# A change to a kernel

A Trainium2 kernel in raw Bass. Each change is traced through the code before it is run; then its result is given, and at the end why.

## The inputs

From the reference program:

~~~python
D_MODEL = 1024
BATCH = 1
SEQ = 2048
DEPTH = 1
DEC_BATCH = 1
DEC_SEQ = 32
PAST_LEN = 256
CHUNK = 64
N_META = 16
META_PAD = (-N_META) % CHUNK
HEAD_DIM = 64
A_HEADS = D_MODEL // 128
A_KV_HEADS = A_HEADS // 4
A_GROUP = A_HEADS // A_KV_HEADS
WINDOW = 128
WIN_CHUNKS = WINDOW // CHUNK
B_HEADS = D_MODEL // 256
SB_BLOCK = 128
C_HEADS = D_MODEL // 256
C_DK = HEAD_DIM
C_DV = HEAD_DIM
CONV_W = 4
GDN_CHUNK = 64
D_A = A_HEADS * HEAD_DIM
D_KV_A = A_KV_HEADS * HEAD_DIM
D_B = B_HEADS * HEAD_DIM
D_C = C_HEADS * C_DV
D_MIX = D_A + D_B + D_C
C_CONV = C_HEADS * (2 * C_DK + C_DV)
N_IN = D_A + 2 * D_KV_A + 3 * D_B + C_CONV + 2 * C_HEADS + D_MIX
RMS_EPS = 1e-6
NEG = -1e30
kernel_name = "hybrid_stream_swa_sb_gdn_step"
_drawn_inputs = setup_inputs
def setup_inputs(seed: int = 0) -> dict:
    key = jax.random.key(seed)
    ks = jax.random.split(key, 20)
    f32 = jnp.float32
    win_rows = min(WINDOW, PAST_LEN)
    nrm = lambda k, shape, scale: scale * jax.random.normal(k, shape, f32)
    dt = jnp.exp(jax.random.uniform(ks[15], (DEPTH, C_HEADS), f32, math.log(1e-3), math.log(1e-1)))
    return {
        'x_prompt': nrm(ks[0], (BATCH, SEQ, D_MODEL), 1.0),
        'x_sample': nrm(ks[1], (DEC_BATCH, DEC_SEQ, D_MODEL), 1.0),
        'cache_a_k': nrm(ks[2], (DEPTH, DEC_BATCH, win_rows, A_KV_HEADS, HEAD_DIM), 1.0),
        'cache_a_v': nrm(ks[3], (DEPTH, DEC_BATCH, win_rows, A_KV_HEADS, HEAD_DIM), 1.0),
        'cache_b_k': nrm(ks[4], (DEPTH, DEC_BATCH, PAST_LEN, B_HEADS, HEAD_DIM), 1.0),
        'cache_b_v': nrm(ks[5], (DEPTH, DEC_BATCH, PAST_LEN, B_HEADS, HEAD_DIM), 1.0),
        'state_c_conv': nrm(ks[6], (DEPTH, DEC_BATCH, CONV_W - 1, C_CONV), 1.0),
        'state_c_ssm': nrm(ks[7], (DEPTH, DEC_BATCH, C_HEADS, C_DK, C_DV), 0.1),
        'meta_tokens': nrm(ks[8], (N_META, D_MODEL), 1.0),
        'norm_pre': 1.0 + nrm(ks[9], (DEPTH, D_MODEL), 0.02),
        'norm_post': 1.0 + nrm(ks[10], (DEPTH, D_MODEL), 0.02),
        'w_in': nrm(ks[11], (DEPTH, D_MODEL, N_IN), D_MODEL ** -0.5),
        'w_out': nrm(ks[12], (DEPTH, D_MIX, D_MODEL), D_MIX ** -0.5),
        'sinks_a': nrm(ks[13], (DEPTH, A_HEADS), 0.5),
        'conv_c': nrm(ks[14], (DEPTH, CONV_W, C_CONV), CONV_W ** -0.5),
        'a_log_c': jnp.log(jax.random.uniform(ks[16], (DEPTH, C_HEADS), f32, 1.0, 16.0)),
        'dt_bias_c': dt + jnp.log(-jnp.expm1(-dt)),
        'onorm_c': 1.0 + nrm(ks[17], (DEPTH, C_DV), 0.02),
    }
def setup_inputs(seed=0):
    import zlib
    import numpy as np
    out = dict(_drawn_inputs(seed))
    spreads = {}
    factors = {}
    for name, (base, spread) in spreads.items():
        noise = np.random.default_rng([zlib.crc32(name.encode()), seed]).standard_normal(out[name].shape)
        drawn = base * np.exp(spread * noise) if base else spread * noise
        out[name] = __import__('jax').numpy.asarray(drawn.astype(out[name].dtype))
    for name, factor in factors.items():
        out[name] = (out[name] * factor).astype(out[name].dtype)
    return out
~~~

## The kernel

This version passes the check below. Parts that the changes do not touch are left out, as marked.

~~~python
from contextlib import ExitStack
import numpy as np
import concourse.bass as bass
from concourse import mybir
F32 = mybir.dt.float32
F32R = mybir.dt.float32r
BF16 = mybir.dt.bfloat16
ALU = mybir.AluOpType
ACT = mybir.ActivationFunctionType
AX = mybir.AxisListType
P = 128
D = 1024
# ... lines 13 to 19 left out
TILES = -(-(SROW + NSAMP) // P)
T = TILES * P
# ... lines 22 to 32 left out
BLOCKS = [(512 * b, min(512, T - 512 * b)) for b in range(-(-T // 512))]
# ... lines 34 to 37 left out
CBLOCKS = [(CW * b, min(CW, T - CW * b)) for b in range(-(-T // CW))]
# ... lines 39 to 76 left out
def stream_layer(nc, io):
    top = ExitStack()
    with top:
        top.enter_context(nc.allow_non_contiguous_dma(reason="short vectors turned onto the partitions"))
# ... lines 81 to 84 left out
        def sb(name, shape, dt=F32, st=top):
            return st.enter_context(nc.sbuf_tensor(fresh(name), shape, dt))
# ... lines 87 to 92 left out
        base = sb("base", [P, KT // 2, T])
# ... lines 94 to 110 left out
        def rows_and_conv(cx, acc, side, begun):
# ... lines 112 to 120 left out
            with ExitStack() as st:
# ... lines 122 to 184 left out
                with nc.Block() as block:
                    @block.sync
                    def _(sp):
# ... lines 188 to 262 left out
                        for q in range(UNITS + NC + 1):
# ... lines 264 to 278 left out
                            if q == 10:
                                sp.wait_ge(zero_ready, 1)
                                for scratch, tiles in ((uT, 9), (sz, KT)):
                                    for c0, w in ((0, PAD), (SROW + NSAMP, T - SROW - NSAMP)):
# ... lines 283 to 759 left out
        def delta_net(cx, side, begun):
            with ExitStack() as st:
                used = [2 * KT * P]
                def carve(*shape):
                    size = int(np.prod(shape))
# ... lines 765 to 1188 left out
        def window_attention():
            with ExitStack() as st:
# ... lines 1191 to 1216 left out
                N = len(units)
# ... lines 1218 to 1229 left out
                with nc.Block() as block:
# ... lines 1231 to 1258 left out
                    def _(pe):
# ... lines 1260 to 1309 left out
                        for n in range(N + 3):
                            if n < N:
# ... lines 1312 to 1317 left out
                            if 2 <= n < N + 2:
# ... lines 1319 to 1325 left out
                    def _(act):
# ... lines 1327 to 1344 left out
                        for n in range(N + 2):
                            if n >= 2:
                                keep(n - 2)
                            if n < N:
# ... lines 1349 to 1356 left out
                                pool.tensor_tensor(dnew[new, :], dnew[new, :], vrow[new, LAST, bcols], ALU.subtract).then_inc(dnew_done, 1)
                                pool.wait_ge(dnew_done, 1)
                            pool.tensor_tensor(vrow[:, m, bcols], vprev[:, m, :], vrow[:, m, bcols], ALU.subtract).then_inc(diff_done, 1)
                        pool.memset(vprev[0:1, 0, :], 0.0).then_inc(first_zero, 1)
                        for n, (m, s) in enumerate(units):
                            if s == 0 and m >= 1:
                                value_differences(m - 1)
                            R, K = rows_of(m), keys(m)
                            pool.wait_ge(exp_done, AG * (n + 1))
                            pool.wait_ge(recip_ready, n + 1)
                            x = pr[0:R, n % 3, :, 0:K]
                            pool.tensor_tensor(x, x, rd[0:R, n % 3, :].unsqueeze(2).to_broadcast([R, AG, K]), ALU.mult).then_inc(normed, 1)
                    @block.vector
                    def _(dve):
                        dve.wait_ge(sink_in, 16)
                        for s in range(2):
                            pairs = lambda ap: ap.rearrange("p (j g) -> p j g", j=AKV)
                            of = pairs(sink[:, :])[:, :, 2 * s:2 * s + 2]
                            dve.tensor_scalar(pairs(nsink[:, s, :]), of, -1.0, None, ALU.mult).then_inc(nsink_ready, 1)
                            dve.tensor_copy(pairs(psink[:, s, :]), of).then_inc(nsink_ready, 1)
                        dve.wait_ge(nsink_ready, 4)
                        def bias(n):
                            m, s = units[n]
                            R, K = rows_of(m), keys(m)
                            dve.wait_ge(scores_ready, n + 1)
                            dve.tensor_reduce(mx[0:R, n % 3, :], b_sc[0:R, n % 2, :, 0:K], AX.X, ALU.max).then_inc(max_ready, 1)
                            dve.wait_ge(max_ready, n + 1)
                            if n >= 3:
                                dve.wait_ge(exp_done, AG * (n - 2))
                            dve.scalar_tensor_tensor(out=nm[0:R, n % 3, :], in0=mx[0:R, n % 3, :], scalar=-SCALE, in1=nsink[0:R, s],
                                                     op0=ALU.mult, op1=ALU.min).then_inc(bias_ready, 1)
                            dve.wait_ge(bias_ready, n + 1)
                            dve.tensor_tensor(se[0:R, n % 3, :], psink[0:R, s], nm[0:R, n % 3, :], ALU.add).then_inc(sink_biased, 1)
                        def norm(n):
                            m, s = units[n]
                            R, K = rows_of(m), keys(m)
                            dve.wait_ge(sink_exp, n + 1)
                            dve.wait_ge(exp_done, AG * (n + 1))
                            dve.tensor_tensor(den[0:R, n % 3, :], den[0:R, n % 3, :], se[0:R, n % 3, :], ALU.add).then_inc(den_ready, 1)
                            dve.wait_ge(den_ready, n + 1)
                            if n >= 3:
                                dve.wait_ge(normed, n - 2)
                            dve.reciprocal(rd[0:R, n % 3, :], den[0:R, n % 3, :]).then_inc(recip_ready, 1)
                        def keep(n):
                            m, s = units[n]
                            R = rows_of(m)
                            dve.wait_ge(pt_ready, n + 1)
                            if n >= 2:
                                dve.wait_ge(o_ready, n - 1)
                            part = key_tiles(m, 0)[-1][1]
                            if m == 0:
                                dve.memset(pt[:, n % 2, 1, :, :], 0.0).then_inc(pt_kept_dve, 1)
                            else:
                                dve.tensor_copy(pt[part, n % 2, 1, :, 0:R], b_pt[0:part.stop - part.start, 1, :, 0:R]).then_inc(pt_kept_dve, 1)
                        def keep_out(m):
                            dve.wait_ge(o_ready, 2 * m + 2)
                            q0, cnt = (SROW, NSAMP) if m == TILES else (m * P, SP0 if m == LAST else P)
                            dve.tensor_copy(reg[:, 0:AG, q0:q0 + cnt], b_o[:, m % 2, :, 0:cnt]).then_inc(o_kept, 1)
                        for n in range(N + 4):
                            if n < N:
                                bias(n)
                            if 2 <= n < N + 2:
                                keep(n - 2)
                            if 1 <= n <= N:
                                norm(n - 1)
                            if n == 1:
                                dve.wait_ge(turned, 1)
                                dve.tensor_copy(kcT[:, :], b_pt[:, 0, 0, :]).then_inc(kct_kept, 1)
                            if n >= 4 and n % 2:
                                keep_out((n - 4) // 2)
                        dve.wait_ge(krow_turned, 1)
                        dve.tensor_copy(krow[:, :, :], b_pt[:, 0, 0:2, :]).then_inc(krow_kept, 1)
        def stick_breaking():
            KC = 512
            TAIL = 12
            QS, KS = 0, 4
            with ExitStack() as st:
                kc = sb("kc", [P, 2, VBW], st=st)
                vc = sb("vc", [P, 2, VBW], st=st)
                kcT = sb("kcT", [P, 2, PAST], st=st)
# ... lines 1437 to 1443 stand in the diff
                b_o = pb("b_o", [P, 512], st)
                krow = sb("krow", [P, 2, 2 * VBW], st=st)
                b_k = pb("b_k", [P, 2 * VBW], st)
                spilled = [sem(f"spilled{b}", st) for b in range(NBLK)]
                qk_in = [sem(f"qk_in{b}", st) for b in range(NBLK)]
                names = ("cache_in turned kct_kept z_ready keep_ready one_ready prod_ready wt_ready wt_kept0 wt_kept1 "
                         "o_ready o_kept part_kept o_stored wo_in vend_ready vend_kept first_zero vc_done").split()
                (cache_in, turned, kct_kept, z_ready, keep_ready, one_ready, prod_ready, wt_ready, wt_kept0, wt_kept1,
                 o_ready, o_kept, part_kept, o_stored, wo_in, vend_ready, vend_kept, first_zero, vc_done) = (sem(n, st) for n in names)
                wt_kept = (wt_kept0, wt_kept1)
                steps = []
                for m in range(TILES + 1):
                    for a in range(2):
                        if m == TILES:
                            steps.append((m, a, 0, PAST + NSAMP, True, True))
                            continue
                        L = (m + 1) * P
                        for k0 in range((L - 1) // KC * KC, -1, -KC):
                            steps.append((m, a, k0, min(KC, L - k0), k0 + KC >= L, k0 == 0))
                N = len(steps)
                rowno = []
                for s_ in steps:
                    rowno.append((rowno[-1] if rowno else -1) + s_[4])
                row_end = [s + 1 for s, s_ in enumerate(steps) if s_[5]]
                HALF_ROW = (T + 1) // 2
# ... lines 1469 to 1475 stand in the diff
                for s in range(N):
                    lo, hi = columns(s)
                    prod_free.append(max([e + 1 for e in range(s) if rowno[e] != rowno[s] and columns(e)[0] < hi and lo < columns(e)[1]], default=0))
                GROUPS = -(-TILES // 2)
                krow_turned, krow_kept, krow_out = sem("krow_turned", st), sem("krow_kept", st), [sem(f"krow_out{i}", st) for i in range(2)]
                assert GROUPS <= TAIL
                def key_group(g):
                    return range(2 * g, min(2 * g + 2, TILES))
                def krow_transfers(parity, g):
                    return 16 * sum(len(b_key_stores(m)) for i in range(parity, g, 2) for m in key_group(i))
                def rows_of(m):
                    return NSAMP if m == TILES else P
                def key_tiles(s, hh):
                    m, a, k0, nk = steps[s][:4]
                    h = 2 * a + hh
                    d = slice(VAW + h * HD, VAW + (h + 1) * HD)
                    if m == TILES:
                        dc = slice(h * HD, (h + 1) * HD)
                        return [(vc[:, 0, dc], slice(0, P), 0), (vc[:, 1, dc], slice(0, P), P), (dnew[new, dc], new, PAST)]
                    return [(vrow[:, k0 // P + t, d], slice(0, P), t * P) for t in range(nk // P)]
                def keep_weights(eng, s, hh, copy):
                    eng.wait_ge(wt_ready, 2 * s + hh + 1)
                    if s >= 2:
                        eng.wait_ge(o_ready, s - 1)
                    R = rows_of(steps[s][0])
                    tiles_ = key_tiles(s, hh)
                    full = [t for t, x in enumerate(tiles_) if x[1].stop - x[1].start == P]
                    first = copy(wt[:, s % 2, hh, 0:len(full), 0:R], b_w[:, hh, 0:len(full), 0:R])
                    if len(full) == len(tiles_):
                        first.then_inc(wt_kept[hh], 1)
                    else:
                        first.then_inc(part_kept, 1)
                        copy(wt[new, s % 2, hh, len(full), 0:R], b_w[0:NSAMP, hh, len(full), 0:R]).then_inc(wt_kept[hh], 1)
                with nc.Block() as block:
                    @block.sync
                    def _(sp):
                        for name, dst in (("cache_b_k", kc), ("cache_b_v", vc)):
                            sp.dma_start(dst[:, :, :], io[name][0, 0].rearrange("(t p) h d -> p t (h d)", p=P)).then_inc(cache_in, 16)
                        vrows = io["cache_b_v"][0, 0].rearrange("t h d -> t (h d)")
                        sp.dma_start(vcprev[1:P, 0, :], vrows[0:P - 1, :]).then_inc(cache_in, 16)
                        sp.dma_start(vcprev[:, 1, :], vrows[P - 1:2 * P - 1, :]).then_inc(cache_in, 16)
                        for b in range(SWAPPED, NBLK):
                            c0, w = BLOCKS[b]
                            sp.dma_start(mix[0:4, :, c0:c0 + w].rearrange("k p t -> p k t"), reg[:, 0:4, c0:c0 + w]).then_inc(spilled[b], 16)
                            sp.dma_start(reg[:, KS:KS + 2, c0:c0 + w], uT[7:9, :, c0:c0 + w].rearrange("k p t -> p k t")).then_inc(qk_in[b], 16)
                            sp.wait_ge(spilled[b], 16)
                            sp.dma_start(reg[:, QS:QS + 2, c0:c0 + w], uT[5:7, :, c0:c0 + w].rearrange("k p t -> p k t")).then_inc(qk_in[b], 16)
                        wo = io["w_out"][0]
                        pieces = [(w_raw[j * CH:(j + 1) * CH, g, :], wo[(j * AG + g) * HD:(j * AG + g + 1) * HD, :])
                                  for g in range(AG) for j in range(AKV)]
                        pieces += [(w_raw[:, k, :], wo[k * P:(k + 1) * P, :]) for k in range(AG, KT)]
                        for g in range(GROUPS):
                            sp.wait_ge(krow_kept, g + 1)
                            for m in key_group(g):
                                for dst, part in b_key_stores(m):
                                    sp.dma_start(dst, krow[part, g % 2, (m % 2) * VBW:(m % 2 + 1) * VBW]).then_inc(krow_out[g % 2], 16)
                            for dst, src in pieces[len(pieces) * g // GROUPS:len(pieces) * (g + 1) // GROUPS]:
                                sp.dma_start(dst, src).then_inc(wo_in, 16)
                        for i in range(2):
                            sp.wait_ge(krow_out[i], krow_transfers(i, GROUPS))
                        sp.wait_ge(wo_in, 16 * len(pieces))
                    @block.tensor
                    def _(pe):
                        def scores(s):
                            m, a, k0, nk, first, last_ = steps[s]
                            R = rows_of(m)
                            if first and a == 0 and m % 4 == 0 and SWAPPED <= m // 4 < NBLK:
                                pe.wait_ge(qk_in[m // 4], 32)
                            if s >= 2:
                                pe.wait_ge(keep_ready, s - 1)
                            q0 = SROW if m == TILES else m * P
                            masks = [(nk - P, M_B)] if first else []
                            if m == TILES:
                                masks = [(PAST, M_B)]
                                for hh in range(2):
                                    half = slice(hh * CH, hh * CH + CH)
                                    pe.matmul(b_z[0:R, s % 2, hh, 0:PAST], reg[half, QS + a, q0:q0 + R], kcT[half, a, :], start=True, stop=True)
                                for hh in range(2):
                                    half = slice(hh * CH, hh * CH + CH)
                                    last = pe.matmul(b_z[0:R, s % 2, hh, PAST:nk], reg[half, QS + a, q0:q0 + R], reg[half, KS + a, SROW:SROW + NSAMP],
# ... lines 1556 to 1567 left out
                        def turn(s):
                            R, c0 = rows_of(steps[s][0]), row_base(s) + steps[s][2]
                            for hh in range(2):
# ... lines 1571 to 1573 left out
                                for t, (_, part, at) in enumerate(key_tiles(s, hh)):
                                    kn = part.stop - part.start
                                    last = pe.transpose(b_w[0:kn, hh, t, 0:R], prod[0:R, hh, c0 + at:c0 + at + kn], ident[0:R, 0:R])
                                last.then_inc(wt_ready, 1)
                        def values(s):
# ... lines 1579 to 1582 left out
                            if first and rowno[s] >= 1:
                                pe.wait_ge(o_kept, rowno[s])
# ... lines 1585 to 1603 left out
                        for s in range(N + 3):
                            if s < N:
# ... lines 1606 to 1612 left out
                                for a in range(2):
                                    for t in range(2):
                                        last = pe.transpose(b_w[:, 0, 2 * a + t, :], kc[:, t, a * P:(a + 1) * P], ident)
                                last.then_inc(turned, 1)
                            if s == 2:
                                pe.wait_ge(kct_kept, 1)
                            if 2 <= s < N + 2:
                                turn(s - 2)
                            if s < N:
                                if 0 <= s - (N - TAIL) < GROUPS:
                                    turn_keys(s - (N - TAIL))
                            if s >= 3:
                                values(s - 3)
                    @block.scalar
                    def _(act):
                        def sigmoids(s):
                            m, a, k0, nk, first, last_ = steps[s]
                            R = rows_of(m)
                            act.wait_ge(z_ready, s + 1)
                            if s >= 2:
                                act.wait_ge(prod_ready, 2 * (s - 1))
                            act.activation(keepb[0:R, s % 2, :, 0:nk], b_z[0:R, s % 2, :, 0:nk], ACT.Sigmoid, scale=-SCALE).then_inc(keep_ready, 1)
                        def keep_keys(g):
                            act.wait_ge(krow_turned, g + 1)
                            if g >= 2:
                                act.wait_ge(krow_out[g % 2], krow_transfers(g % 2, g))
                            width = VBW * len(key_group(g))
                            act.activation(krow[:, g % 2, 0:width], b_k[:, 0:width], ACT.Copy).then_inc(krow_kept, 1)
                        for s in range(N + 2):
                            if s < N:
                                sigmoids(s)
                            if s >= 2:
                                keep_weights(act, s - 2, 0, lambda o, i: act.activation(o, i, ACT.Copy))
                            if s < N:
                                if 0 <= s - (N - TAIL) < GROUPS:
                                    keep_keys(s - (N - TAIL))
                    @block.gpsimd
                    def _(pool):
                        def store_outputs(b, tiles_done):
                            c0, w = BLOCKS[b]
                            pool.wait_ge(o_kept, 2 * tiles_done)
                            pool.dma_start(mix[4:6, :, c0:c0 + w].rearrange("k p t -> p k t"), reg[:, QS:QS + 2, c0:c0 + w]).then_inc(o_stored, 16)
                        pool.memset(vcprev[0:1, 0, :], 0.0).then_inc(first_zero, 1)
                        for b in range(NBLK - 1):
                            store_outputs(b, 4 * (b + 1))
                        store_outputs(NBLK - 1, TILES + 1)
                        pool.wait_ge(o_stored, 16 * NBLK)
                    @block.vector
                    def _(dve):
                        def open_row(s):
                            m, a, k0, nk, first, last_ = steps[s]
                            R, c0 = rows_of(m), row_base(s) + k0
                            if prod_free[s]:
                                dve.wait_ge(wt_ready, 2 * prod_free[s])
                            if first:
                                dve.memset(prod[0:R, :, c0 + nk:c0 + nk + 1], 1.0).then_inc(one_ready, 1)
                                dve.wait_ge(one_ready, rowno[s] + 1)
                            else:
                                dve.wait_ge(prod_ready, 2 * s)
                            dve.wait_ge(keep_ready, s + 1)
                        def scan(s, hh):
                            m, a, k0, nk, first, last_ = steps[s]
                            R, c0 = rows_of(m), row_base(s) + k0
                            kv = keepb[0:R, s % 2, hh, 0:nk][:, ::-1]
                            dve.tensor_tensor_scan(prod[0:R, hh, c0:c0 + nk][:, ::-1], kv, kv, prod[0:R, hh, c0 + nk:c0 + nk + 1],
                                                   ALU.mult, ALU.bypass).then_inc(prod_ready, 1)
                        def keep_out(row):
                            m, a = row // 2, row % 2
                            q0, cnt = (SROW, NSAMP) if m == TILES else (m * P, SP0 if m == LAST else P)
                            dve.tensor_scalar(reg[:, QS + a, q0:q0 + cnt], b_o[:, 0:cnt], vend[:, a, m:m + 1], None, ALU.add).then_inc(o_kept, 1)
                        for s in range(N + 4):
                            if s == 1:
                                dve.wait_ge(turned, 1)
                                dve.tensor_copy(kcT[:, :, :], b_w[:, 0, :, :].rearrange("p (a t) k -> p a (t k)", a=2)).then_inc(kct_kept, 1)
                                dve.wait_ge(vend_ready, 1)
                                dve.tensor_copy(vend[:, :, :], b_k[:, 0:2 * (TILES + 1)].rearrange("p (a m) -> p a m", a=2)).then_inc(vend_kept, 1)
                                dve.wait_ge(cache_in, 64)
                                dve.wait_ge(first_zero, 1)
                                dve.tensor_tensor(vc[:, :, :], vcprev[:, :, :], vc[:, :, :], ALU.subtract).then_inc(vc_done, 1)
                                dve.wait_ge(vend_kept, 1)
# ... lines 1693 to 1705 stand in the diff
        def output():
            with ExitStack() as st:
                whi, wlo = (sb(n, [P, KT, D], F32R, st=st) for n in ("whi", "wlo"))
                mhi, mlo = (sb(n, [P, 3, KT, P], F32R, st=st) for n in ("mhi", "mlo"))
                zsig = sb("zsig", [P, 3, RAWZ, P], st=st)
                gpost = sb("gpost", [P, D], st=st)
                xres = sb("xres", [P, 3, D], st=st)
                ssq, lnv, rstd = (sb(n, [P, 3], st=st) for n in ("ssq", "lnv", "rstd"))
                yy = sb("yy", [P, 3, D], st=st)
                b_y = pb("b_y", [P, 3, D], st)
                mix_in, x_in, y_out = ([sem(f"{n}{i}", st) for i in range(3)] for n in ("mix_in", "x_in", "y_out"))
                names = "gpost_in w_hi w_lo z_sig z_gated gated m_hi m_lo y_ready sq_done ln_done rstd_done normed summed".split()
                (gpost_in, w_hi, w_lo, z_sig, z_gated, gated, m_hi, m_lo, y_ready, sq_done, ln_done, rstd_done, normed,
                 summed) = (sem(n, st) for n in names)
                xp, yp = io["x_prompt"][0], io["y_prompt"][0]
                LOOPS = (TILES - 8) // 3
                SPLIT0 = 5
                mixed, gates = (sb(n, [P, 3, KT, P], st=st) for n in ("mixed", "gates"))
                mtile = lambda s: mixed[:, s]
                ztile = lambda s, k: gates[:, s, 0:k, :]
                exact = lambda n: isinstance(n, int)
                def rows(ap, n, base):
                    return ap[bass.ds(n * P + base, P), :]
                def steps(eng, step):
                    def written_out(n):
                        step(lambda d: (n + d, (n + d) % 3, (n + d) // 3), lambda d: n + d < TILES)
                    for n in range(3):
                        written_out(n)
                    with eng.Fori(0, LOOPS) as i:
                        for u in range(3):
                            step(lambda d: (3 * i + (u + 3 + d), (u + d) % 3, i + (1 + (u + d) // 3)), lambda d: True)
                    for n in range(3 * LOOPS + 3, TILES):
                        written_out(n)
                def reuse(eng, semaphore, n):
                    if not exact(n) or n >= 3:
                        eng.wait_ge(semaphore, n - 2)
                with nc.Block() as block:
                    @block.sync
                    def _(sp):
                        def load(n, s, q):
                            c = slice(n * P, (n + 1) * P) if exact(n) else bass.ds(n * P, P)
                            reuse(sp, m_lo, n)
                            sp.dma_start(mtile(s), mix[:, :, c].rearrange("k p t -> p k t")).then_inc(mix_in[s], 16)
                            sp.dma_start(ztile(s, KT), sz[:, :, c].rearrange("k p t -> p k t")).then_inc(mix_in[s], 16)
                            reuse(sp, summed, n)
                            if exact(n) and n == 0:
                                sp.dma_start(xres[CH:P, s, :], xp[0:CH, :]).then_inc(x_in[s], 32)
                            elif exact(n) and n == LAST:
                                sp.dma_start(xres[0:SP0, s, :], xp[SEQ - SP0:SEQ, :]).then_inc(x_in[s], 16)
                                sp.dma_start(xres[SP0:SP0 + NSAMP, s, :], io["x_sample"][0]).then_inc(x_in[s], 16)
                            else:
                                sp.dma_start(xres[:, s, :], rows(xp, n, -CH)).then_inc(x_in[s], 32)
                        def step(ahead, has):
                            n, s, q = ahead(0)
                            if exact(n) and n == 1:
                                sp.dma_start(gpost[:, :], io["norm_post"].to_broadcast([P, D])).then_inc(gpost_in, 16)
                            load(n, s, q)
                        steps(sp, step)
                    @block.tensor
                    def _(pe):
                        def step(ahead, has):
                            n, s, q = ahead(0)
                            pe.wait_ge(m_lo, n + 1)
                            reuse(pe, normed, n)
                            for c in range(2):
                                cols = slice(c * 512, (c + 1) * 512)
                                for k in range(KT):
                                    if exact(n) and n == 0 and c == 0:
                                        pe.wait_ge(w_lo, k + 1)
                                    for p, (m_, w_) in enumerate(((mhi, whi), (mhi, wlo), (mlo, whi))):
                                        last = pe.matmul(b_y[:, s, cols], m_[:, s, k, :], w_[:, k, cols],
                                                         start=(k == 0 and p == 0), stop=(k == KT - 1 and p == 2))
                            last.then_inc(y_ready, 1)
                        steps(pe, step)
                    @block.scalar
                    def _(act):
                        def z_sigmoid(n, s, q):
                            act.wait_ge(mix_in[s], 32 * q + 32)
                            reuse(act, z_gated, n)
                            act.activation(zsig[:, s], ztile(s, RAWZ), ACT.Sigmoid).then_inc(z_sig, 1)
# ... lines 1786 to 1884 left out
        reg = sb("reg", [P, 6, T], st=mixers)
# ... lines 1886 to 1900 left out
def build(nc, arrays):
# ... lines 1902 to 1906 left out
    for name, tiles in (("mix", KT), ("uT", 9), ("sz", KT), ("cv", 6)):
        io[name] = nc.dram_tensor(name + "_scratch", (tiles, P, T), F32, kind="Internal").ap()
    io["hs"] = nc.dram_tensor("hs_scratch", (2, KT, P, T), F32, kind="Internal").ap()
# ... lines 1910 to 1919 left out
~~~

## The check

Each version is built for the chip and then run in the instruction-level simulator with its race detector on. The run must end, and the outputs must be finite and agree with the reference within bounds. A version can fail by a data race, a semaphore race, a deadlock, NaN or inf, wrong values, a read of memory that it has not written, or a refusal by the build. The simulator fills memory that was never written with NaN and refuses most reads of bytes that still belong to an earlier tile.

## Change 1, to the kernel above

~~~diff
--- before.py
+++ after.py
@@ -1437,7 +1437,7 @@
                 keepb = sb("keepb", [P, 2, 2, KC], st=st)
                 vcprev = sb("vcprev", [P, 2, VBW], st=st)
                 vend = sb("vend", [P, 2, TILES + 1], st=st)
-                prod = sb("prod", [P, 2, T + 1], st=st)
+                prod = sb("prod", [P, 2, 2 * (T + 1)], st=st)
                 wt = sb("wt", [P, 2, 2, 4, P], st=st)
                 b_z = pb("b_z", [P, 2, 2, KC], st)
                 b_w = pb("b_w", [P, 2, 4, P], st)
@@ -1469,7 +1469,7 @@
                 def row_base(s):
                     m = steps[s][0]
                     short = m == TILES or (m + 1) * P < HALF_ROW
-                    return rowno[s] % 2 * HALF_ROW if short else 0
+                    return rowno[s] % 4 * HALF_ROW if short else rowno[s] % 2 * (T + 1)
                 def columns(s):
                     return row_base(s) + steps[s][2], row_base(s) + steps[s][2] + steps[s][3] + 1
                 prod_free = []
@@ -1693,13 +1693,10 @@
                             if s >= 4 and steps[s - 4][5]:
                                 dve.wait_ge(o_ready, s - 3)
                                 keep_out(rowno[s - 4])
-                            copy_first = s < N and prod_free[s] >= s - 1
-                            if copy_first and s >= 2:
-                                keep_weights(dve, s - 2, 1, lambda o, i: dve.tensor_copy(o, i))
                             if s < N:
                                 open_row(s)
                                 scan(s, 0)
-                            if 2 <= s < N + 2 and not copy_first:
+                            if 2 <= s < N + 2:
                                 keep_weights(dve, s - 2, 1, lambda o, i: dve.tensor_copy(o, i))
                             if s < N:
                                 scan(s, 1)
~~~

### Trace

1. Hunks in order.
 - `prod` grows from `[P, 2, T + 1]` to `[P, 2, 2 * (T + 1)]`.
 - `row_base` changes: short rows go to `rowno % 4 * HALF_ROW`, long rows to `rowno % 2 * (T + 1)`. `columns`, `prod_free`, `scan`, `open_row` and the transposes of `turn` follow it.
 - The DVE loop loses `copy_first`. `keep_weights(dve, s - 2, 1, ...)`, which waits on `wt_ready` and increments `wt_kept1`, now always sits between `scan(s, 0)` and `scan(s, 1)`, after `open_row(s)`.

2. Sizes. The definitions of `SROW` and `NSAMP` are left out. The inputs give 64 meta and pad rows plus 2048 prompt rows, and `rows(xp, n, -CH)` and `xp[SEQ - SP0:SEQ, :]` at `LAST` agree with that layout. So `SROW` = 2112, `NSAMP` = 32, `TILES` = 17, T = 2176, `HALF_ROW` = 2177 // 2 = 1088. `PAST` is 256.

3. Does `prod` fit? It grows by 2 * 2177 * 4 = 17416 bytes per partition. The allocations of lines 94 to 110 and 1886 to 1900 are left out, so a total cannot be formed. This place stays open as a modest risk.

4. Are the new indices inside `prod`, with 4354 columns? The short test `(m + 1) * P < HALF_ROW` holds for m = 0 to 7. The widest short row starts at 3 * 1088 = 3264 and ends at 3264 + 1025 = 4289. The long row with m = 16 and odd number ends at 2177 + 2177 = 4354. Both fit, and the bounds question closes.

5. Why did the copy come first? `open_row(s)` waits with `dve.wait_ge(wt_ready, 2 * prod_free[s])`. A value of `prod_free[s]` = s asks for both halves of `turn(s - 1)`. `b_w` is `[P, 2, 4, P]`, with no index by step, so half 1 of `turn(s - 1)` overwrites what `keep_weights(dve, s - 2, 1, ...)` reads. With `prod_free[s]` = s - 1, only `turn(s - 2)` is needed; the copy that frees its bank is that of s - 3, already issued in DVE trip s - 1. So only equality with s is dangerous. The question becomes whether any step still has it.

6. First rows. Row 0 is at 0, row 1 at 1088, row 2 at 2176, row 3 at 3264, row 4 again at 0. Neighbouring rows are disjoint, and reuse is four rows back. Nothing there reaches s.

7. Middle: m = 7 has rows 14 and 15 at 2176 and 3264. Row 16 (m = 8, L = 1152) takes [0, 1153), clear of row 15. Row 17 takes [2177, 3330); it overlaps rows 14 and 15, but row 16 with three steps lies between. Later long rows alternate between [0, 2177) and [2177, 4354), so a neighbour never overlaps. These close by `rowno[s] % 2 * (T + 1)`.

8. Last trips. m = 16 gives rows 32 and 33, long; row 33 has base 2177, and its last step (k0 = 0, nk = 512) covers [2177, 2690). m = 17 is short by `m == TILES`: row 34 has base 34 % 4 * 1088 = 2176, nk = 288, and covers [2176, 2465). The two intersect. Row 34 is step s = N - 2 and row 33's last step is N - 3 = s - 1, so `prod_free[N - 2]` = N - 2 = s.

9. Following that trip. DVE in trip N - 2 enters `open_row` and waits for `wt_ready` >= 2(N - 2). That count needs half 1 of `turn(N - 3)`, issued by PE in trip N - 1. Its guard is among lines 1571 to 1573, left out. However, half 1 of `b_w` still holds step N - 4, read only by `keep_weights(dve, N - 4, 1, ...)`, which DVE now issues after the blocked `open_row`. The write must follow that read, and `wt_kept1` is the count made by `copy(...).then_inc(wt_kept[hh], 1)`. PE waits for DVE's copy; DVE waits for PE's turn. The Trainium skill's PSUM page says the hardware does not arbitrate a bank between engines, so a semaphore has to keep that order. In the earlier code `copy_first` was true here and issued the copy before the wait.

10. Can another engine break the cycle? `act` issues only half 0 through `keep_weights(act, s - 2, 0, ...)`. No printed line other than the DVE copy raises `wt_kept1`.

11. Row 35 sits at [3264, 3553). Row 34 ends at 2465, and the latest overlapping step of row 33 is k0 = 1024, at [3201, 3714), four steps back. That one would be safe if reached.

12. Ranking. The circular wait at step N - 2 occurs on every schedule, caused by base 2176 against base 2177. Space is unproved, and less likely. The forecast is that DVE and PE wait on each other at the sample rows.

Verdict before the run: it deadlocks (chance of passing: 4 in 100).

### Result

The version deadlocked.

~~~text
DeadlockException: Deadlock detected!
simulate(): machine quiescent with 14 timeline(s) still parked — deadlock:
  Core 0: DVE waits for PE, PE waits for DVE.
  The program has branches, so an instruction said to be still to come may never run.
  Core 0: DVE is stuck at I-18044 (Memset, kernel.py:1668): wt_ready_244 (Sem127) is 179 and must be >= 180. PE I-16575 (Matmult, kernel.py:1576) would add 1, but comes 3 instructions after I-16572, where PE is stuck; 4 more instructions would add to it.
  Core 0: PE is stuck at I-16572 (Matmult, kernel.py:1576): wt_kept1_246 (Sem129) is 88 and must be >= 89. DVE I-18050 (TensorCopy, kernel.py:1700) would add 1, but comes 4 instructions after I-18044, where DVE is stuck; 3 more instructions would add to it.
  Core 0: PL is stuck at I-17225 (DMACopy, kernel.py:1654): o_kept_248 (Sem131) is 33 and must be >= 36. DVE I-18066 (TensorScalarPtr, kernel.py:1682) would add 1, but comes 15 instructions after I-18044, where DVE is stuck; 2 more instructi
~~~

## Trying a fix

Steps 8 and 9 found it: N = 92, and 180 in DVE's line is 2 * `prod_free[90]`; PE's 89 is the copy of step 88. The short branch of `row_base` must place row 34 clear of row 33; lower-half bases keep `copy_first` removed.

~~~diff
--- before.py
+++ after.py
@@ -1470,5 +1470,5 @@
                     m = steps[s][0]
                     short = m == TILES or (m + 1) * P < HALF_ROW
-                    return rowno[s] % 4 * HALF_ROW if short else rowno[s] % 2 * (T + 1)
+                    return rowno[s] % (2 if m == TILES else 4) * HALF_ROW if short else rowno[s] % 2 * (T + 1)
                 def columns(s):
                     return row_base(s) + steps[s][2], row_base(s) + steps[s][2] + steps[s][3] + 1
~~~

Row 34 takes [0, 289) and row 35 [1088, 1377), both below row 33's base 2177 and apart. Their latest overlaps lie in row 32, steps 84 and 82, so `prod_free` becomes 85 and 83, far below 90 and 91. No allocation changes, and the earlier rows keep their places. The remaining risk is a fault after step 90 or a race that the deadlock hid; it looks small. Chance of passing: 93 in 100.

The patched version passed the check.

The pass confirms that the sample rows' new bases break the cycle of waits and that no further fault shows after step 90 in the simulator; the patched version was not run on a chip. It cures the fault by layout, with no added wait. It gives up the four-base rotation for rows 34 and 35 alone, which still have separate bases. By the code, restoring `copy_first` would also break the cycle (not run), but would undo a hunk of the change.

## Why change 1 failed

A wait must not stand ahead, in its engine's own program, of the only work that lets its count arrive. The Trainium skill's page on hangs names unsatisfiable semaphore waits as a cause; this cycle lies in the program's own order and counts, so a chip would hang too (not run). In the passing kernel rows 33 and 34 also overlapped, both at base 0, but `copy_first` issued the copy before `open_row`; the change deleted it.

The trace in hindsight. The forecast was right. Step 8 decided it, by comparing base 2176 with base 2177, and steps 9 and 10 followed the wait round.

Step 9 rested on the left-out guard in `turn`; the message settles it, since PE is stuck on `wt_kept1`. Step 2 inferred left-out definitions; the wait for `o_kept` >= 36 agrees with 17 tiles. Step 3's doubt about space is settled, because the build went through to simulation. Step 11's claim about row 35 was not reached by the failing run, and the patched version moves that row to another base, so its pass does not test the claim.

To carry over. When a change removes a reordering that let a copy precede a wait because new buffer bases should make that wait old, recompute the overlaps for every step, the seam where one base formula meets another included, and check that each awaited count can arrive without work issued after the wait.
